# A change to a kernel

A Trainium2 kernel in raw Bass. Each change is traced through the code before it is run; then its result is given, and at the end why.

## The inputs

From the reference program:

~~~python
D_MODEL = 2048
BATCH = 1
SEQ = 256
DEPTH = 1
N_META = 16
GRID_W = 64
Q_BLOCK = 128
HEAD_DIM = 128
MIX_WIDTH = D_MODEL
A_WIDTH = MIX_WIDTH // 2
A_HEADS = A_WIDTH // HEAD_DIM
A_KV_HEADS = 2
A_GROUP = A_HEADS // A_KV_HEADS
B_WIDTH = MIX_WIDTH - A_WIDTH
B_V_DIM = HEAD_DIM
B_QK_DIM = HEAD_DIM // 2
B_HEADS = B_WIDTH // B_V_DIM
ROPE_THETA = 10000.0
NORM_EPS = 1e-6
A_Q_COLS = A_HEADS * HEAD_DIM
A_KV_COLS = A_KV_HEADS * HEAD_DIM
A_GATE_COLS = A_WIDTH
B_QK_COLS = B_HEADS * 2 * B_QK_DIM
B_V_COLS = B_HEADS * B_V_DIM
B_GATE_COLS = B_WIDTH
IN_PROJ_SIZES = (A_Q_COLS, A_KV_COLS, A_KV_COLS, A_GATE_COLS,
                 B_QK_COLS, B_QK_COLS, B_V_COLS, B_GATE_COLS)
IN_PROJ_WIDTH = sum(IN_PROJ_SIZES)
SPLIT_POINTS = tuple(int(c) for c in np.cumsum(IN_PROJ_SIZES)[:-1])
CHUNK = 64
LEFT_CHUNKS = 8
BAND = LEFT_CHUNKS + 1
N_HEADS = 16
HEAD_DIM_2 = 64
ATTN_WIDTH = N_HEADS * HEAD_DIM_2
MAX_REL = 128
POOL_WINDOWS = (2, 4, 8, 16)
EPS = 1e-6
def setup_inputs(seed=0):
    out = dict(first_inputs(seed))
    for name, value in second_inputs(seed + 1).items():
        if name != "x":
            out[name + "_2"] = value
    return out
def setup_inputs(seed=0):
    import zlib
    import numpy as np
    out = dict(_drawn_inputs(seed))
    spreads = {}
    factors = {'q_norm_g': 8.0,
     'k_norm_g': 8.0,
     'lambda_q1': 2.761,
     'lambda_k2': 8.0,
     'subln_g': 3.221,
     'post_norm_g': 3.805,
     'norm_mix_2': 7.481,
     'rel_bias_2': 30.648,
     'pool_scale_2': 8.0,
     'norm_ffn_2': 21.121,
     'norm_final_2': 7.42}
    for name, (base, spread) in spreads.items():
        noise = np.random.default_rng([zlib.crc32(name.encode()), seed]).standard_normal(out[name].shape)
        drawn = base * np.exp(spread * noise) if base else spread * noise
        out[name] = __import__('jax').numpy.asarray(drawn.astype(out[name].dtype))
    for name, factor in factors.items():
        out[name] = (out[name] * factor).astype(out[name].dtype)
    return out
~~~

## The kernel

This version passes the check below. Parts that the changes do not touch are left out, as marked.

~~~python
import numpy as np
import concourse.bass as bass
from concourse import mybir
from concourse.alu_op_type import AluOpType as ALU
F32 = mybir.dt.float32
F32R = mybir.dt.float32r
ACT = mybir.ActivationFunctionType
AX = mybir.AxisListType.X
P = 128
D = 2048
KT = D // P
TOK = 256
TT = TOK // P
META = 16
KEYS = TOK + META
KEY_TILES = ((0, 96), (96, 96), (192, 80))
CW = 512
EPS = 1e-6
# ... lines 19 to 28 left out
W1 = (("qb", 0, 5), ("kb", 0, 7), ("kb", 1, 8), ("vb", 0, 9), ("kva", 0, 2), ("vb", 1, 10), ("qb", 1, 6),
      ("qa", 0, 0), ("qa", 1, 1), ("ga", 0, 3), ("ga", 1, 4), ("gb", 0, 11), ("gb", 1, 12))
KVA = 4
Q_WOUT = len(W1)
# ... lines 33 to 46 left out
def use_of(b, half=0):
# ... lines 48 to 57 left out
XT_PARTS = ((0, 2), (2, 4), (4, 8), (8, 12), (12, 16))
# ... lines 59 to 71 left out
G_X, G_Y, G_H1, G_POOL, G_ATT, G_MERGED, G_H2, G_FF = 0, 8, 16, 24, 28, 32, 40, 48
# ... lines 73 to 78 left out
def dims(ap, *free):
    return bass.AP(tensor=ap.tensor, offset=ap.offset, ap=[list(ap.ap[0])] + [list(f) for f in free])
class Chain:
    def __init__(self, engine, sem):
        self.engine, self.sem, self.n = engine, sem, 0
    def step(self, instruction):
        instruction.then_inc(self.sem, 1)
        self.n = self.n + 1
        return self.n
    def after(self, n):
        self.engine.wait_ge(self.sem, n)
def build(nc, t, out):
    from contextlib import ExitStack
    ctx = ExitStack()
    with ctx:
        base = (nc.sbuf_base + 63) // 64 * 64
        top = [base]
        def place(name, shape, dt=F32, at=None):
            size = 4 * int(np.prod(shape[1:]))
            if at is None:
                at = top[0]
                top[0] = at + (size + 31) // 32 * 32
            return nc.alloc_sbuf_tensor_at(name, shape, dt, offset=at)
        raw = place("raw", [P, 4, 4, CW])
        whi = place("whi", [P, 4, 2, CW], F32R)
        wlo = place("wlo", [P, 4, 2, CW], F32R)
        xres = place("xres", [P, TT, D])
# ... lines 106 to 117 left out
        ident, gcol = start_c[:, 0:P], start_c[:, P:P + 56]
# ... lines 119 to 127 left out
        o_1 = o_r + 2 * 4 * KT * META
        qtb = place("qtb", [P, B_HEADS, TOK], at=o_1)
        ktb = place("ktb", [P, B_HEADS, KEYS], at=o_1 + 8192)
        vb = place("vb", [P, 3, 1024], at=o_1 + 16896)
        qta = place("qta", [P, 8, TOK], at=o_1 + 29184)
        kta = place("kta", [P, 2, KEYS], at=o_1 + 37376)
        va = place("va", [P, 3, 256], at=o_1 + 39552)
        rope = place("rope", [P, 10, P], at=o_1 + 42624)
        dist = place("dist", [P, TT, KEYS], at=o_1 + 47744)
        alibi = place("alibi", [P, 4, KEYS], at=o_1 + 49920)
        junk = place("junk", [P, P], at=o_1 + 54272)
        junk2 = place("junk2", [P, P], at=o_1 + 62656)
        subg = place("subg", [P, P], at=o_1 + 54784)
        tmp = place("tmp", [P, TT, CW], at=o_1 + 55296)
        pbuf3 = place("pbuf3", [P, 2, KEYS], at=o_1 + 59392)
        rbc = place("rbc", [P, KEYS], at=o_1 + 61568)
        grow = place("grow", [P, D], at=o_h)
# ... lines 145 to 151 stand in the diff
        zeros = place("zeros", [P, CW], F32R, at=o_s)
        stgm = place("stgm", [META, CW], at=o_ybuf + 11776)
        lamt = place("lamt", [P, 4, 64], at=o_1 + 39552)
        gq = place("gq", [P, 2, P], at=o_1 + 40576)
        q2t = place("q2t", [P, 8, TOK], at=o_r)
        k2t = place("k2t", [P, 8, TOK], at=o_r + 8192)
        v2 = place("v2", [P, TT, 1024], at=o_r + 16384)
        ya = place("ya", [P, TT, 1024], at=o_r + 24576)
# ... lines 160 to 170 left out
        rbc2 = place("rbc2", [P, TOK], at=o_pt + 4 * 3 * P)
# ... lines 172 to 179 left out
        rbc3 = place("rbc3", [P, TOK], at=o_ybuf + 10240)
# ... lines 181 to 186 left out
        aux = [ctx.enter_context(nc.psum_tensor(f"aux{i}", [P, CW], F32)) for i in range(2)]
# ... lines 188 to 191 left out
        ss = st[:, 0:3]
        lam = st[:, 6:7]
        lsum = st[:, 8:10]
        half = st[:, 12:32]
# ... lines 196 to 204 left out
        def sem(name):
            return ctx.enter_context(nc.semaphore(name))
        raw_in = [sem(f"raw_in{u}") for u in range(4)]
        hi_ready, lo_ready, piece_used = sem("hi_ready"), sem("lo_ready"), sem("piece_used")
        stat_hi, stat_ready = sem("stat_hi"), sem("stat_ready")
        meta_scaled, meta_hi, meta_stat = sem("meta_scaled"), sem("meta_hi"), sem("meta_stat")
        rows_taken = sem("rows_taken")
        aux_ready = sem("aux_ready")
# ... lines 213 to 223 stand in the diff
        turned = sem("turned")
        rbc_ready = sem("rbc_ready")
        scores_ready, biased, negmax, exped, probs = sem("scores_ready"), sem("biased"), sem("negmax"), sem("exped"), sem("probs")
        pt_ready, osq, ovar, attended, y_scaled = sem("pt_ready"), sem("osq"), sem("ovar"), sem("attended"), sem("y_scaled")
        alibi_ready, rope_squares, roped = sem("alibi_ready"), sem("rope_squares"), sem("roped")
        qk_taken = sem("qk_taken")
        silu_a, gated = sem("silu_a"), sem("gated")
        ysq, post_scaled, yvar, yrstd, h1_ready, h1sq, h1var, h1rstd = (
            sem("ysq"), sem("post_scaled"), sem("yvar"), sem("yrstd"), sem("h1_ready"), sem("h1sq"), sem("h1var"),
            sem("h1rstd"))
        mask_set, pooled, gate_b, merged_a, merged = (
            sem("mask_set"), sem("pooled"), sem("gate_b"), sem("merged_a"), sem("merged"))
        gate_a, gate_b_out = sem("gate_a"), sem("gate_b_out")
        gate_b_sum, a_sum, b_sum = sem("gate_b_sum"), sem("a_sum"), sem("b_sum")
        h2_added, h2sq, h2var, h2rstd = sem("h2_added"), sem("h2sq"), sem("h2var"), sem("h2rstd")
        ff_out, ff_silu, ff_gate, ff_up = sem("ff_out"), sem("ff_silu"), sem("ff_gate"), sem("ff_up")
        ff_gate_sum, ff_up_sum = sem("ff_gate_sum"), sem("ff_up_sum")
        down_added, half_added = sem("down_added"), sem("half_added")
        last_sq, last_var, last_rstd, out_ready = sem("last_sq"), sem("last_var"), sem("last_rstd"), sem("out_ready")
        out_gained, out_last = sem("out_gained"), sem("out_last")
        dve_steps, pool_steps, act_steps = sem("dve_steps"), sem("pool_steps"), sem("act_steps")
        block = ctx.enter_context(nc.Block())
        use = {}
        def block_taken(b, half=1):
# ... lines 248 to 261 left out
        def late(pe, q, j, transpose_group, aux_bank, aux_used):
            if q not in LATE or j != 4:
                return
            for s in (LATE[q], LATE[q] + 1):
                if s < G_ATT:
# ... lines 267 to 274 left out
                    done.then_inc(aux_ready, 1)
# ... lines 276 to 344 left out
        def _(pe):
            uses = [0]
            free_at = [None, None]
            def aux_bank():
                b = uses[0] % 2
                if free_at[b] is not None:
                    pe.wait_ge(*free_at[b])
                return aux[b]
            def aux_used(name, free):
                free_at[uses[0] % 2] = free
                use[name] = uses[0] + 1
                uses[0] += 1
            def piece(slot, first, last, banks, stat, kt0):
                for k in range(2):
                    start, stop = first and k == 0, last and k == 1
                    hi, lo = whi[:, slot, k, :], wlo[:, slot, k, :]
# ... lines 361 to 366 left out
            def piece_turned(j, banks, hi_of, lo_of, first=None):
                for k in range(2):
                    kt = 2 * j + k
                    if first is not None:
                        pe.wait_ge(*first[k])
                    for c in range(4):
                        o = banks[c // 2][:, c % 2 * TOK:(c % 2 + 1) * TOK]
                        hi, lo = (w[:, j % 4, k, c * P:(c + 1) * P] for w in (whi, wlo))
# ... lines 375 to 378 left out
            def piece_halved(j, p):
                for k in range(4):
                    kt = 4 * (j % 4) + k
                    for c in range(2):
                        at = 256 * (k % 2) + c * P
                        hi, lo = (w[:, j % 4, k // 2, at:at + P] for w in (whi, wlo))
# ... lines 385 to 389 left out
            def piece_summed(slot, p, both, kt0, tiles=KT):
                for k in range(4):
                    kt = kt0 + k
                    for c in range(2):
                        at = 256 * (k % 2) + c * P
                        hi, lo = (w[:, slot, k // 2, at:at + P] for w in (whi, wlo))
# ... lines 396 to 399 left out
            def back_to_rows(b, half):
# ... lines 401 to 404 left out
                if (b, half) != (KVA, 0):
                    for at, tiles in ((0, KEY_TILES[0:2]), (1, KEY_TILES[2:3])):
# ... lines 407 to 411 left out
                        done.then_inc(aux_ready, 1)
                        aux_used((("rows", "last rows")[at], n), (rows_taken, n + 1))
                    return
                for i in range(TT):
                    for c in range(2):
                        done = nc.tensor.transpose(bank[:, i * 256 + c * P:i * 256 + (c + 1) * P], src[:, c, i * P:(i + 1) * P], ident)
                done.then_inc(aux_ready, 1)
                aux_used(("rows", n), (rows_taken, n + 1))
                bank = aux_bank()
                for c in range(2):
# ... lines 422 to 435 stand in the diff
                return hhi[:, kt, i * P:(i + 1) * P], hlo[:, kt, i * P:(i + 1) * P]
            def y_stat(kt, i):
                hi, lo = (yhi, ylo) if kt < 8 else (hhi, hlo)
                return hi[:, kt, i * P:(i + 1) * P], lo[:, kt, i * P:(i + 1) * P]
            def m_stat(kt, i):
                return mhi[:, kt, i * P:(i + 1) * P], mlo[:, kt, i * P:(i + 1) * P]
            def transpose_group(s, src, kt):
                bank = aux_bank()
# ... lines 444 to 447 left out
                done.then_inc(aux_ready, 1)
# ... lines 449 to 474 left out
            def transpose_probs(n):
                pe.wait_ge(*((probs, n + 1) if is_b(n) else (exped, n + 1)))
                if n < ITEMS1:
                    for i in range(1 if is_b(n) else 2):
# ... lines 479 to 482 left out
                        done.then_inc(aux_ready, 1)
                        aux_used(("pt", n, i), (pt_ready, n + 1))
                else:
# ... lines 486 to 489 left out
                    done.then_inc(aux_ready, 1)
                    aux_used(("pt", n, 0), (pt_ready, n + 1))
            def attend(n):
# ... lines 493 to 509 left out
                done.then_inc(aux_ready, 1)
# ... lines 511 to 522 left out
            def transpose_heads(name, tiles):
# ... lines 524 to 528 left out
                done.then_inc(aux_ready, 1)
# ... lines 530 to 536 left out
            for b in range(Q_WOUT):
                for j in range(8):
                    g = 8 * b + j
                    attention(g)
                    if b == Q_WOUT - 1 and j in (1, 2, 6):
                        k = (1, 2, 6).index(j)
                        pe.wait_ge(gated, (1, 1, 2)[k])
                        transpose_group(G_Y + k, ybuf, 2 * k)
                    prev = b - 1
                    if j == 7 and (b, 0) in BACK:
                        back_to_rows(b, 0)
# ... lines 548 to 557 stand in the diff
                        transpose_heads(("kam", 0), [(stgm[:, k * P:(k + 1) * P], META) for k in range(2)])
                    if what == "qa" and j == 7:
                        pe.wait_ge(roped, 3 + 2 * (prev - 6))
                        head_pair(("t", prev, 0), 0)
                    if b >= 2 and W1[b - 2][0] == "qa" and j == 0:
                        head_pair(("t", b - 2, 1), 2)
                    if b == 0:
                        pe.wait_ge(stat_ready, G_X + j + 1)
# ... lines 566 to 583 left out
            for c in range(4):
                b = Q_WOUT + c
                for j in range(8):
# ... lines 587 to 590 left out
                    if c == 0:
                        pe.wait_ge(stat_ready, G_Y + j + 1)
# ... lines 593 to 710 left out
            for j in range(8):
                m = j // 2
                if j == 0:
                    pe.wait_ge(stat_ready, G_FF + last + 1)
# ... lines 715 to 719 left out
        def _(sp):
            def rows(ap, n):
                return bass.AP(tensor=ap.tensor, offset=0, ap=[[0, P], [1, n]])
            def quad(q, srcs):
                for u in range(4):
                    sp.wait_ge(lo_ready, 8 * (q - 1) + 2 * u + 2)
                    sp.dma_start(raw[:, u], srcs[u].rearrange("(k p) n -> p k n", p=P)).then_inc(raw_in[u], 16)
            def halved_block(q, w, c0):
                for u in range(4):
                    sp.wait_ge(lo_ready, 8 * (q - 1) + 2 * u + 2)
                    src = w[u % 2 * 1024:(u % 2 + 1) * 1024, bass.ds(c0 + u // 2 * 256, 256)]
                    sp.dma_start(raw[:, u].rearrange("p a (b n) -> p (a b) n", n=256),
                                 src.rearrange("(k p) n -> p k n", p=P)).then_inc(raw_in[u], 16)
            def branch_block(q, ws, c0):
                for u in range(4):
                    sp.wait_ge(lo_ready, 8 * (q - 1) + 2 * u + 2)
                    src = ws[u // 2][:, c0 + u % 2 * 256:c0 + (u % 2 + 1) * 256]
                    sp.dma_start(raw[:, u].rearrange("p a (b n) -> p (a b) n", n=256),
                                 src.rearrange("(k p) n -> p k n", p=P)).then_inc(raw_in[u], 16)
# ... lines 739 to 741 left out
                return [w[bass.ds(r0, CW), u * CW:(u + 1) * CW] for u in range(4)]
            w1, w2, wgu, wdn = t["w_in"][0], t["w_in_2"][0], t["w_gate_up_2"][0], t["w_down_2"][0]
            first = [w.rearrange("(k p) n -> p k n", p=P) for w in column_block(w1, W1[0][2] * CW)]
# ... lines 745 to 761 stand in the diff
            sp.dma_start(gq[:, 1, :], rows(t["k_norm_g"], P)).then_inc(consts_in, 16)
# ... lines 763 to 774 stand in the diff
                if Q_W2 + c in SUMMED:
                    halved_block(Q_W2 + c, w2, c * CW)
                else:
                    quad(Q_W2 + c, column_block(w2, c * CW))
                if c == 1:
                    sp.wait_ge(stat_ready, G_Y + 8)
                    sp.dma_start(invc[:], t["invc_t"]).then_inc(poolw_in, 16)
                    sp.dma_start(poolw[:], t["pool_w_2"][0].rearrange("g (k p) e -> p (g k) e", p=P)).then_inc(poolw_in, 16)
# ... lines 783 to 790 left out
            sp.wait_ge(merged, 4)
            sp.dma_start(gfin[:], rows(t["norm_final_2"], D)).then_inc(gfin_in, 16)
# ... lines 793 to 799 left out
            for scaled, n in OUT_ORDER:
                i, c = (OUT_V if scaled == "V" else OUT_S)[n]
                cs = slice(c * CW, (c + 1) * CW)
                sp.wait_ge(out_ready if scaled == "V" else out_last, n + 1)
                sp.dma_start(out[0, i * P:(i + 1) * P, cs], outb[:, i, cs]).then_inc(out_done, 16)
            sp.wait_ge(out_done, 16 * len(OUT_ORDER))
        @block.scalar
        def _(act):
            chain = Chain(act, act_steps)
            def split(q, j):
                g = 8 * q + j
# ... lines 811 to 816 stand in the diff
                    act.wait_ge(raw_in[0], 16)
                if j % 2 == 0:
                    act.wait_ge(raw_in[j // 2], 16 * (q + 1))
                if not isinstance(g, int) or g >= 4:
                    act.wait_ge(piece_used, g - 3)
                nc.scalar.activation(whi[:, j % 4], raw[:, j // 2, 2 * (j % 2):2 * (j % 2) + 2, :], ACT.Copy).then_inc(hi_ready, 1)
            def stat_group(s):
                hi, _, g = stat_home(s)
                if G_MERGED <= s < G_H2:
                    act.wait_ge(merged, (s - G_MERGED) // 2 + 1)
                    nc.scalar.activation(hi, gates[:, 2 * (s - G_MERGED):2 * (s - G_MERGED) + 2, :], ACT.Copy).then_inc(stat_hi, 1)
                    return
                if s < G_Y:
                    act.wait_ge(x_in[XT_PART[s]], 16)
# ... lines 831 to 834 left out
                act.wait_ge(aux_ready, use["stat", s])
                bank = aux[(use["stat", s] - 1) % 2]
                if g is None:
                    nc.scalar.activation(hi, bank[:], ACT.Copy).then_inc(stat_hi, 1)
                else:
                    nc.scalar.activation(hi[:, 0, :], bank[:, 0:TOK], ACT.Copy, scale=gcol[:, g:g + 1])
                    nc.scalar.activation(hi[:, 1, :], bank[:, TOK:CW], ACT.Copy, scale=gcol[:, g + 1:g + 2]).then_inc(stat_hi, 1)
            def attention_early(g):
                n = item_at(g, 7, 6)
                if n is not None:
                    for i in range(2 if is_a(n) else 1):
                        act.wait_ge(aux_ready, use["pt", n, i])
# ... lines 847 to 854 left out
                if n is not None and is_b(n):
                    act.wait_ge(aux_ready, use["o", n])
                    nc.scalar.activation(junk2[:], aux[(use["o", n] - 1) % 2][:, 0:HD], ACT.Square,
                                         accum_out=sm[:, n, 4:5]).then_inc(osq, 1)
            def attention(g):
                b, a = item_at(g, 4, 3), item_at(g, 3)
                n = a if a is not None and is_a(a) else b if b is not None and not is_a(b) else None
                if n is not None:
                    act.wait_ge(negmax, n + 1)
                    for i in range(2):
                        keys = KEYS if n < ITEMS1 else P * (i + 1)
                        e = pslot(n)[:, i, 0:keys]
                        done = nc.scalar.activation(e, sbank[i][:, 0:KEYS] if is_a(n) else e, ACT.Exp,
# ... lines 868 to 873 stand in the diff
            stat_group(G_X)
            def meta_hi_part():
                act.wait_ge(meta_scaled, 1)
                nc.scalar.activation(xhi[:, :, TOK:KEYS], mtmp[:], ACT.Copy).then_inc(meta_hi, 1)
            def block1_side(b, j):
                prev = b - 1
# ... lines 880 to 886 stand in the diff
                        act.wait_ge(roped, 7)
                    if prev >= 11:
                        act.wait_ge(gated, prev - 10)
                    for i in range(TT):
                        done = nc.scalar.activation(dst[:, i, :], acc[use_of(prev) % 2][i][:], ACT.Silu if what == "gb" else ACT.Copy,
                                                    scale=ss[:, i:i + 1])
                    done.then_inc(evicted, 1)
            def take_rows(b, half):
# ... lines 895 to 903 left out
                if (b, half) != (KVA, 0):
                    act.wait_ge(aux_ready, use["rows", n])
                    nc.scalar.activation(dst[0:96, 0:2, :], aux[(use["rows", n] - 1) % 2][0:96, :].rearrange("p (i c) -> p i c", c=256), ACT.Copy)
                    act.wait_ge(aux_ready, use["last rows", n])
                    nc.scalar.activation(dst[0:80, 2, :], aux[(use["last rows", n] - 1) % 2][0:80, 0:256], ACT.Copy).then_inc(rows_taken, 1)
                    return
                act.wait_ge(aux_ready, use["rows", n])
                nc.scalar.activation(dst, aux[(use["rows", n] - 1) % 2][:].rearrange("p (i c) -> p i c", c=256), ACT.Copy)
                act.wait_ge(aux_ready, use["meta rows", n])
                nc.scalar.activation(dst_meta, aux[(use["meta rows", n] - 1) % 2][0:META, 0:256], ACT.Copy).then_inc(rows_taken, 1)
# ... lines 914 to 931 left out
            def take(name, dst, width, done=None):
                act.wait_ge(aux_ready, use[name])
                nc.scalar.activation(dst, aux[(use[name] - 1) % 2][:, 0:width], ACT.Copy).then_inc(done or qk_taken, 1)
# ... lines 935 to 943 left out
            for b in range(Q_WOUT):
                for j in range(8):
                    if b == Q_WOUT - 1 and j in (4, 5):
# ... lines 947 to 949 left out
                    if b == 0 and j == 0:
                        stat_group(G_X + 1)
                    if b == 0 and j in (1, 3, 5):
                        stat_group(G_X + j + 1)
# ... lines 954 to 971 stand in the diff
                    attention(8 * b + j)
                    if b:
                        if j == 1 and (b - 1, 0) in BACK:
# ... lines 975 to 984 left out
            for c in range(4):
                b = Q_WOUT + c
                for j in range(8):
# ... lines 988 to 990 left out
                    if c == 0 and j == 2:
                        block1_side(b, 2)
                        act.dma_start(grow[:], bass.AP(tensor=t["post_norm_g"].tensor, offset=0, ap=[[0, P], [1, D]])).then_inc(grow_in, 16)
# ... lines 994 to 1002 left out
            for c in range(12):
                b = Q_W2 + c
                for j in range(8):
# ... lines 1006 to 1013 left out
                    if c == 0 and j > 2:
                        stat_group(G_H1 + j - 1)
                        if j >= 4:
                            k = j - 4
                            for i in range(TT):
                                act.wait_ge(h1_ready, TT * (k + 1) + i + 1)
                                done = nc.scalar.activation(tmp[:, 0, :], xres[:, i, k * CW:(k + 1) * CW], ACT.Square,
                                                            accum_out=ssx[:, i, k:k + 1])
                                chain.after(chain.step(done)) if (i, k) != (TT - 1, 3) else done.then_inc(h1sq, 1)
# ... lines 1023 to 1132 left out
        def _(dve):
# ... lines 1134 to 1144 left out
            def stat_group(s):
                hi, lo, g = stat_home(s)
# ... lines 1147 to 1225 left out
            def attention_early(g):
                n = item_at(g, 8)
                if n is not None and is_b(n):
                    dve.wait_ge(osq, n + 1)
                    nc.vector.tensor_scalar(sm[:, n, 4:5], sm[:, n, 4:5], 1.0 / HD, EPS, ALU.mult, ALU.add).then_inc(ovar, 1)
# ... lines 1231 to 1245 left out
            def meta_parts():
                dve.wait_ge(metat_in, 16)
                nc.vector.tensor_tensor(mtmp[:], metat[:],
                                        dims(gcol[:, 0:KT], [1, KT], [0, META]), ALU.mult).then_inc(meta_scaled, 1)
# ... lines 1250 to 1270 left out
            def take_scaled(b, dst, r, scale=1.0):
                dve.wait_ge(turned, TURNED[b, 1])
                nc.vector.scalar_tensor_tensor(dst, dst, scale, dims(r, [0, 4], [1, TOK]), ALU.mult, ALU.mult).then_inc(turned, 1)
            def four_tiles(dst, banks):
# ... lines 1275 to 1280 stand in the diff
                    take_scaled(b - 1, qtb[:, 4:8, :], rbc[:, 0:TOK], SCALE_B)
                if j == 6 and b in HALVED:
                    block, half, pieces = b, 0, 8 * b + 4
# ... lines 1284 to 1287 left out
                what, part = W1[block][:2]
# ... lines 1289 to 1300 left out
            for b in range(Q_WOUT):
                for j in range(8):
                    if b == Q_WOUT - 1 and j in (4, 5):
# ... lines 1304 to 1306 left out
                    if b == 0 and j == 0:
                        stat_group(G_X + 1)
                    if b == 0 and j in (1, 3, 5):
                        stat_group(G_X + j + 1)
                        stat_group(G_X + j + 2)
# ... lines 1312 to 1318 stand in the diff
                                                                  ALU.mult, ALU.add, lsum[:, k:k + 1])
# ... lines 1320 to 1326 stand in the diff
                            tab = rope[:, n, :]
                            if n in (0, 1, 4, 5, 6):
                                s = chain.step(nc.vector.tensor_tensor(tab, tab, g, ALU.mult))
                            else:
                                tv = tab.rearrange("p (c s i) -> p c s i", c=2, s=2)
                                gv = g.rearrange("p (c s i) -> p c s i", c=2, s=2)
                                for k in range(2):
# ... lines 1334 to 1344 stand in the diff
                    attention(8 * b + j)
                    if (b, j) in GATE_STEPS:
                        times_gate(GATE_STEPS.index((b, j)))
            def post_scale(b):
                c = b - Q_WOUT
                if c == 0:
                    dve.wait_ge(grow_in, 16)
                    dve.wait_ge(stat_ready, G_Y + 8)
                cs = slice(c * CW, (c + 1) * CW)
                for i in range(TT):
                    dve.wait_ge(ysq, TT * c + i + 1)
# ... lines 1356 to 1360 left out
            def total(src, dst, sem_out, sq, n):
                dve.wait_ge(sq, n)
                chain.after(chain.step(nc.vector.reduce_sum(dst, src, AX)))
                nc.vector.tensor_scalar(dst, dst, 1.0 / D, EPS, ALU.mult, ALU.add).then_inc(sem_out, 1)
# ... lines 1365 to 1381 left out
            def h1_chunk(c0, c1):
                cs = slice(c0, c1)
                for i in range(TT):
                    x = xres[:, i, cs]
                    nc.vector.scalar_tensor_tensor(x, ybuf[:, i, cs], rp[:, i:i + 1], x, ALU.mult, ALU.add).then_inc(h1_ready, 1)
# ... lines 1387 to 1390 left out
            def summed2(c, j):
# ... lines 1392 to 1395 left out
                if j == 3 and Q_W2 + c - 1 in SUMMED:
                    dst, scale = home2(c - 1)
                    take_scaled(Q_W2 + c - 1, dst, rbc2[:], scale)
            for c in range(12):
                b = Q_W2 + c
                for j in range(8):
                    split(b, j)
                    attention_early(8 * b + j)
                    if c == 0 and j == 2:
                        post_scale(b - 1)
                        dve.wait_ge(post_scaled, 4)
                        dve.wait_ge(yrstd, 1)
                        h1_chunk(0, CW // 2)
                        h1_chunk(CW // 2, CW)
                        stat_group(G_H1)
                        stat_group(G_H1 + 1)
                        h1_chunk(CW, 2 * CW)
                    if c == 0 and j > 2:
# ... lines 1414 to 1420 left out
                    if c == 1 and j == 4:
                        dve.wait_ge(rbc_ready, 2)
# ... lines 1423 to 1436 left out
            for c in range(4):
                for half_q in range(2):
                    q = Q_MIX + 2 * c + half_q
                    for j in range(8):
# ... lines 1441 to 1447 left out
                        if half_q == 1 and j == 3:
                            dve.wait_ge(gate_b_sum, 2 * c + 2)
                            nc.vector.tensor_tensor(gate_now[:], gate_now[:], dims(rbc2[:], [0, 4], [1, TOK]), ALU.mult).then_inc(gate_b_out, 1)
# ... lines 1451 to 1461 left out
            def h2_add(c):
                dve.wait_ge(piece_used, 8 * (Q_WO2 + c) + 8)
                x = xres[:, :, c * CW:(c + 1) * CW]
                nc.vector.tensor_tensor(x, pair[(U_WO2 + c) % 2][:], x, ALU.add).then_inc(h2_added, 1)
# ... lines 1466 to 1616 left out
        def _(pool):
            chain = Chain(pool, pool_steps)
            def rsqrt(v):
                shape = v.shape[1]
                return nc.gpsimd.tensor_tensor(v, v, half[0:v.shape[0], 0:shape], ALU.pow)
            def rotate(r, src, rows, heads, table):
# ... lines 1623 to 1644 left out
                nc.gpsimd.tensor_tensor(by_head(src), by_head(t0), dims(rs, [1, heads], [0, HD]), ALU.mult).then_inc(roped, 1)
            def block1(g):
                n = item_at(g, -6)
                if n is not None and is_b(n):
                    if n == 0:
                        pool.wait_ge(consts_in, 80)
# ... lines 1651 to 1654 left out
                if n is not None and is_b(n):
                    pool.wait_ge(ovar, n + 1)
                    r = sm[:, n, 4:5]
                    chain.after(chain.step(rsqrt(r)))
                    pool.wait_ge(attended, n + 1)
                    y = ybuf[:, n % 2, 1024 + n // 2 * HD:1024 + (n // 2 + 1) * HD]
                    nc.gpsimd.tensor_scalar(y, y, r, None, ALU.mult).then_inc(y_scaled, 1)
                b, j = g // 8, g % 8
# ... lines 1663 to 1670 stand in the diff
                    if j == 5:
                        rotate(2, stgm[:, 0:256], META, 2, (6, 9))
                if b and W1[b - 1][0] == "qa" and j in (3, 4):
                    rotate(3 + 2 * (b - 8) + j - 3, stg[:, j - 3, :], P, 4, (j - 3, 2 + j - 3))
            pool.wait_ge(half_set, 1)
            for g in range(8 * Q_WOUT):
                block1(g)
            pool.wait_ge(yvar, 1)
            rsqrt(rp).then_inc(yrstd, 1)
            pool.wait_ge(h1var, 1)
            rsqrt(r2).then_inc(h1rstd, 1)
# ... lines 1682 to 1703 left out
            rsqrt(r3).then_inc(h2rstd, 1)
            with pool.Fori(0, FF_CHUNKS) as i:
                pool.wait_ge(ff_silu, i + 1)
                nc.gpsimd.tensor_tensor(fgate[:], fgate[:], dims(rbc3[:], [0, 4], [1, TOK]), ALU.mult).then_inc(ff_gate, 1)
            pool.wait_ge(last_var, 1)
            rsqrt(r4).then_inc(last_rstd, 1)
def tables():
# ... lines 1711 to 1721 left out
        rope[:len(part), n] = part
    qpos = META + np.arange(TOK).reshape(TT, P).T
    kpos = np.concatenate([META + np.arange(TOK), np.arange(META)])
    dist = np.abs(qpos[:, :, None] - kpos[None, None, :]).astype(f)
# ... lines 1726 to 1732 stand in the diff
    import numpy as np
    from concourse import bacc
    from concourse.bass_utils import run_bass_kernel_spmd
    nc = bacc.Bacc("TRN2", target_bir_lowering=False, num_devices=1)
    arrays = {name: np.ascontiguousarray(inputs[name]) for name in INPUTS}
# ... lines 1738 to 1741 left out
    for name, rows in (("x_t", inputs["x"][0]), ("meta_t", inputs["meta_tokens"])):
# ... lines 1743 to 1749 left out
~~~

## The check

Each version is built for the chip and then run in the instruction-level simulator with its race detector on. The run must end, and the outputs must be finite and agree with the reference within bounds. A version can fail by a data race, a semaphore race, a deadlock, NaN or inf, wrong values, a read of memory that it has not written, or a refusal by the build. The simulator fills memory that was never written with NaN and refuses most reads of bytes that still belong to an earlier tile.

## Change 1, to the kernel above

~~~diff
--- before.py
+++ after.py
@@ -145,7 +145,9 @@
         yhi = place("yhi", [P, 8, TOK], F32R, at=o_1)
         ylo = place("ylo", [P, 8, TOK], F32R, at=o_1 + 8192)
         xt = place("xt", [P, KT, TOK], at=o_ybuf)
-        metax = place("metax", [META, D], at=o_1 + 8192)
+        metasq = place("metasq", [P, KT, META], at=o_1 + 29184)
+        xsum = place("xsum", [P, 2, TOK], at=o_1 + 30208)
+        metasum = place("metasum", [P, META], at=o_1 + 32256)
         metat = place("metat", [P, KT, META], at=o_1 + 37376)
         mtmp = place("mtmp", [P, KT, META], at=o_1 + 38400)
         turn = [place("turn0", [P, 2, KEYS], at=o_ybuf), place("turn1", [P, 2, KEYS], at=o_s)]
@@ -213,11 +215,11 @@
         x_in = [sem(f"x_in{c}") for c in range(len(XT_PARTS))]
         first_in, first_hi, first_lo = sem("first_in"), sem("first_hi"), sem("first_lo")
         xres_in, metat_in = sem("xres_in"), sem("metat_in")
-        meta_in, start_in, ident_in, consts_in = sem("meta_in"), sem("start_in"), sem("ident_in"), sem("consts_in")
+        start_in, ident_in, consts_in = sem("start_in"), sem("ident_in"), sem("consts_in")
         lam_in, grow_in, poolw_in, gfin_in = sem("lam_in"), sem("grow_in"), sem("poolw_in"), sem("gfin_in")
         bias2_in = sem("bias2_in")
         out_done = sem("out_done")
-        squares1, var1, rstd1 = sem("squares1"), sem("var1"), sem("rstd1")
+        squares1, sums1, var1, rows_rstd = sem("squares1"), sem("sums1"), sem("var1"), sem("rows_rstd")
         rope_tables, zeroed, half_set, lam_sums, lam_exp, lam_ready = (
             sem("rope_tables"), sem("zeroed"), sem("half_set"), sem("lam_sums"), sem("lam_exp"), sem("lam_ready"))
         evicted = sem("evicted")
@@ -422,14 +424,29 @@
                     done = nc.tensor.transpose(bank[0:META, c * P:(c + 1) * P], src[:, c, TOK:KEYS], ident)
                 done.then_inc(aux_ready, 1)
                 aux_used(("meta rows", n), (rows_taken, n + 1))
-            def broadcast_r(r, name, meta=False):
+            def sum_squares():
+                bank = aux_bank()
+                minus_half = dims(half[:, 0:1], [0, P])
+                for k in range(2):
+                    pe.wait_ge(sums1, k + 1)
+                    nc.tensor.matmul(bank[:, 0:TOK], minus_half, xsum[:, k, :], start=k == 0, stop=k == 1)
+                pe.wait_ge(sums1, 3)
+                nc.tensor.matmul(bank[:, TOK:KEYS], minus_half, metasum[:], start=True, stop=True).then_inc(aux_ready, 1)
+                aux_used("sumsq", (var1, 1))
+            def rows_of_r():
+                pe.wait_ge(rbc_ready, 1)
+                pe.wait_ge(ident_in, 16)
+                bank = aux_bank()
+                for i in range(TT):
+                    done = nc.tensor.transpose(bank[:, i * P:(i + 1) * P], rbc[:, i * P:(i + 1) * P], ident)
+                done.then_inc(aux_ready, 1)
+                aux_used("rows of r", (rows_rstd, 1))
+            def broadcast_r(r, name):
                 bank = aux_bank()
                 for i in range(TT):
                     done = nc.tensor.matmul(bank[:, i * P:(i + 1) * P], dims(r[:, i:i + 1], [0, P]), ident, start=True, stop=True)
-                if meta:
-                    done = nc.tensor.matmul(bank[:, TOK:KEYS], dims(r[0:META, 2:3], [0, P]), ident[0:META, 0:META], start=True, stop=True)
                 done.then_inc(aux_ready, 1)
-                aux_used(name, (rbc_ready, {"rbc": 1, "rbc2": 2, "rbc3": 3}[name]))
+                aux_used(name, (rbc_ready, {"rbc2": 2, "rbc3": 3}[name]))
             def x_stat(kt, i):
                 return xhi[:, kt, i * P:(i + 1) * P], xlo[:, kt, i * P:(i + 1) * P]
             def h_stat(kt, i):
@@ -548,10 +565,10 @@
                     if j == 4 and (prev, 1) in BACK:
                         back_to_rows(prev, 1)
                     what = W1[prev][0] if b else None
-                    if b == 1 and j == 1:
-                        pe.wait_ge(ident_in, 16)
-                        pe.wait_ge(rstd1, 1)
-                        broadcast_r(ss, "rbc", meta=True)
+                    if b == 1 and j == 2:
+                        sum_squares()
+                    if b == 2 and j == 2:
+                        rows_of_r()
                     if what == "kva" and j == 6:
                         pe.wait_ge(roped, 3)
                         head_pair(("ka", 0), 0)
@@ -745,17 +762,15 @@
             def x_part(c):
                 lo, hi = XT_PARTS[c]
                 sp.dma_start(xt[:, lo:hi, :], t["x_t"][:, lo:hi, :]).then_inc(x_in[c], 16)
-            x_part(0)
-            sp.dma_start(gcol, t["start_c"][:, P:P + 56]).then_inc(start_in, 16)
-            sp.dma_start(raw[:, 0, 0:2], first[0][:, 0:2]).then_inc(first_in, 16)
-            x_part(1)
+            for k in range(2):
+                sp.dma_start(raw[:, 0, k], first[0][:, k]).then_inc(first_in, 16)
             sp.dma_start(raw[:, 0, 2:4], first[0][:, 2:4]).then_inc(raw_in[0], 16)
             for u in range(1, 4):
+                sp.dma_start(raw[:, u], first[u]).then_inc(raw_in[u], 16)
                 x_part(u + 1)
-                sp.dma_start(raw[:, u], first[u]).then_inc(raw_in[u], 16)
             sp.dma_start(metat[:], t["meta_t"]).then_inc(metat_in, 16)
+            halved_block(1, w1, W1[1][2] * CW)
             sp.dma_start(ident, t["start_c"][:, 0:P]).then_inc(ident_in, 16)
-            sp.dma_start(xres[:], t["x"][0].rearrange("(i p) d -> p i d", p=P)).then_inc(xres_in, 16)
             for name, dst in (("rope_t", rope[:]), ("dist_t", dist[:])):
                 sp.dma_start(dst, t[name]).then_inc(consts_in, 16)
             sp.dma_start(gq[:, 0, :], rows(t["q_norm_g"], P)).then_inc(consts_in, 16)
@@ -763,12 +778,14 @@
             sp.dma_start(subg[:], rows(t["subln_g"], P)).then_inc(consts_in, 16)
             for n, name in enumerate(("lambda_q1", "lambda_k1", "lambda_q2", "lambda_k2")):
                 sp.dma_start(lamt[:, n, :], rows(t[name], 64)).then_inc(lam_in, 16)
-            for q in range(1, Q_WOUT):
+            for q in range(2, Q_WOUT):
                 c0 = W1[q][2] * CW
                 if q in HALVED:
                     halved_block(q, w1, c0)
                 else:
                     quad(q, column_block(w1, c0))
+                if q == 3:
+                    sp.dma_start(xres[:], t["x"][0].rearrange("(i p) d -> p i d", p=P)).then_inc(xres_in, 16)
             for c in range(4):
                 quad(Q_WOUT + c, column_block(t["w_out"][0], c * CW))
             for c in range(12):
@@ -811,6 +828,7 @@
                 if isinstance(g, int) and g == 0:
                     act.wait_ge(first_in, 16)
                     nc.scalar.activation(whi[:, 0, 0], raw[:, 0, 0], ACT.Copy).then_inc(first_hi, 1)
+                    act.wait_ge(first_in, 32)
                     nc.scalar.activation(whi[:, 0, 1], raw[:, 0, 1], ACT.Copy).then_inc(hi_ready, 1)
                     return
                 if isinstance(g, int) and g == 1:
@@ -868,6 +886,10 @@
                                                     bias=sm[:, n, i:i + 1], scale=SCALE_A if is_a(n) else 1.0,
                                                     accum_out=sm[:, n, 2 + i:3 + i])
                     done.then_inc(exped, 1)
+            act.dma_start(gcol, t["start_c"][:, P:P + 56]).then_inc(start_in, 16)
+            for c in range(2):
+                lo, hi = XT_PARTS[c]
+                act.dma_start(xt[:, lo:hi, :], t["x_t"][:, lo:hi, :]).then_inc(x_in[c], 16)
             act.wait_ge(half_set, 1)
             nc.scalar.activation(sm[:, 0, :], half[:, 0:5], ACT.Exp)
             act.wait_ge(start_in, 16)
@@ -880,7 +902,7 @@
                 if j == 2 and prev in EVICTED:
                     act.wait_ge(piece_used, 8 * b)
                     if prev == 7:
-                        act.wait_ge(rstd1, 1)
+                        act.wait_ge(rows_rstd, 1)
                     what = W1[prev][0]
                     dst = tmp if prev in (9, 11) else stg
                     if prev == 9:
@@ -954,18 +976,17 @@
                         stat_group(G_X + j + 2)
                     if b == 0 and j == 7:
                         meta_hi_part()
-                    if b == 0 and j == 4:
-                        act.dma_start(metax[:], t["meta_tokens"]).then_inc(meta_in, 16)
-                    if b == 0 and j == 7:
-                        act.wait_ge(meta_in, 16)
-                        nc.scalar.activation(metax[:], metax[:], ACT.Square, accum_out=ss[0:META, 2:3]).then_inc(squares1, 1)
                     if b == 1 and j < 2:
-                        act.wait_ge(xres_in, 16)
-                        nc.scalar.activation((vb, qta)[j][:].rearrange("p a b -> p (a b)")[:, 0:D], xres[:, j, :], ACT.Square,
-                                             accum_out=ss[:, j:j + 1]).then_inc(squares1, 1)
-                    if b == 1 and j == 3:
-                        take("rbc", rbc[:], KEYS, rbc_ready)
-                    if b == 2 and j == 0:
+                        act.wait_ge(stat_ready, G_X + 4 + 4 * j)
+                        y = xt[:, 8 * j:8 * j + 8, :]
+                        nc.scalar.activation(y, y, ACT.Square).then_inc(squares1, 1)
+                    if b == 1 and j == 1:
+                        nc.scalar.activation(metasq[:], metat[:], ACT.Square).then_inc(squares1, 1)
+                    if b == 2 and j == 4:
+                        act.wait_ge(aux_ready, use["rows of r"])
+                        bank = aux[(use["rows of r"] - 1) % 2]
+                        nc.scalar.activation(ss[:, 0:2], dims(bank[:, 0:1], [P, 2]), ACT.Copy).then_inc(rows_rstd, 1)
+                    if b == 4 and j == 0:
                         act.wait_ge(lam_sums, 1)
                         nc.scalar.activation(lsum, lsum, ACT.Exp).then_inc(lam_exp, 1)
                     block1_take_late(b, j)
@@ -1275,6 +1296,8 @@
                 return [(dst[:, c, :], banks[c // 2][:, c % 2 * TOK:(c % 2 + 1) * TOK]) for c in range(4)]
             def turned1(b, j):
                 if b == 1 and j == 3:
+                    dve.wait_ge(aux_ready, use["sumsq"])
+                    nc.vector.tensor_scalar(rbc[:], aux[(use["sumsq"] - 1) % 2][:, 0:KEYS], -2.0 / D, EPS, ALU.mult, ALU.add).then_inc(var1, 1)
                     dve.wait_ge(rbc_ready, 1)
                     take_turned(8, four_tiles(qtb, acc[0]), rbc[:, 0:TOK], SCALE_B)
                 if j == 3 and b - 1 in SUMMED:
@@ -1312,7 +1335,7 @@
                     if b == 0 and j == 7:
                         meta_parts()
                     turned1(b, j)
-                    if b == 1 and j == 5:
+                    if b == 3 and j == 5:
                         dve.wait_ge(lam_in, 64)
                         for k in range(2):
                             done = nc.vector.tensor_tensor_reduce(junk[:, 64 * k:64 * k + 64], lamt[:, 2 * k, :], lamt[:, 2 * k + 1, :], 1.0, 0.0,
@@ -1320,7 +1343,7 @@
                             if k == 0:
                                 s = chain.step(done)
                         done.then_inc(lam_sums, 1)
-                    if b == 1 and j == 6:
+                    if b == 3 and j == 7:
                         dve.wait_ge(consts_in, 80)
                         for n in range(10):
                             g = gq[:, 0 if n < 4 else 1, :]
@@ -1334,11 +1357,13 @@
                                     s = chain.step(nc.vector.tensor_tensor(tv[:, :, k, :], tv[:, :, k, :], gv[:, :, 1 - k, :], ALU.mult))
                         chain.after(s)
                         nc.vector.tensor_scalar(subg[:], subg[:], 1.0 - LAMBDA_INIT, None, ALU.mult).then_inc(rope_tables, 1)
+                    if b == 1 and j in (0, 1):
+                        dve.wait_ge(squares1, j + 1)
+                        nc.vector.reduce_sum(xsum[:, j, :], xt[:, 8 * j:8 * j + 8, :].rearrange("p k t -> p t k"), AX).then_inc(sums1, 1)
                     if b == 1 and j == 1:
                         dve.wait_ge(squares1, 3)
-                        chain.after(chain.step(nc.vector.tensor_scalar(ss[:, 0:2], ss[:, 0:2], 1.0 / D, EPS, ALU.mult, ALU.add)))
-                        nc.vector.tensor_scalar(ss[0:META, 2:3], ss[0:META, 2:3], 1.0 / D, EPS, ALU.mult, ALU.add).then_inc(var1, 1)
-                    if b == 2 and j == 1:
+                        nc.vector.reduce_sum(metasum[:], metasq[:].rearrange("p k t -> p t k"), AX).then_inc(sums1, 1)
+                    if b == 4 and j == 1:
                         dve.wait_ge(lam_exp, 1)
                         chain.after(chain.step(nc.vector.tensor_tensor(lam, lsum[:, 0:1], lsum[:, 1:2], ALU.subtract)))
                         nc.vector.tensor_scalar(lam, lam, LAMBDA_INIT, None, ALU.add).then_inc(lam_ready, 1)
@@ -1663,8 +1688,7 @@
                 if b == 1:
                     if j == 0:
                         pool.wait_ge(var1, 1)
-                        chain.after(chain.step(rsqrt(ss[:, 0:2])))
-                        rsqrt(ss[0:META, 2:3]).then_inc(rstd1, 1)
+                        nc.gpsimd.tensor_tensor(rbc[:], rbc[:], dims(half[:, 0:1], [0, KEYS]), ALU.pow).then_inc(rbc_ready, 1)
                 if b == KVA + 1:
                     if j in (3, 4):
                         rotate(j - 3, stg[:, j - 3, 0:256], P, 2, (4 + j - 3, 7 + j - 3))
@@ -1726,7 +1750,7 @@
     count = np.minimum(np.arange(16)[None, :] + 1, 2 << np.arange(4)[:, None])
     invc = np.broadcast_to((1.0 / count).astype(f), (P, 4, 16)).copy()
     return {"rope_t": rope, "dist_t": dist, "invc_t": invc}
-INPUTS = ("x", "meta_tokens", "w_in", "q_norm_g", "k_norm_g", "lambda_q1", "lambda_k1", "lambda_q2",
+INPUTS = ("x", "w_in", "q_norm_g", "k_norm_g", "lambda_q1", "lambda_k1", "lambda_q2",
           "lambda_k2", "subln_g", "w_out", "post_norm_g", "w_in_2", "pool_w_2",
           "w_branch_a_2", "w_branch_b_2", "w_out_2", "w_gate_up_2", "w_down_2", "norm_final_2")
 def kernel(**inputs):
~~~

### Trace

1. Hunks in order.
- Placement: `metax` goes. `metasq` sits at o_1+29184, `xsum` at +30208, `metasum` at +32256.
- Semaphores: `meta_in` and `rstd1` go; `sums1` and `rows_rstd` come.
- PE: `sum_squares`, `rows_of_r`; the `meta` branch of `broadcast_r` goes; calls at (1,2) and (2,2).
- SP: `raw[:, 0, 0:2]` is loaded by two DMAs on `first_in`; x parts 2 to 4 stay here; `halved_block(1)` moves before `ident`; `xres` moves after q=3.
- ACT: a second `first_in` wait at 32; `gcol` and x parts 0 and 1 are issued here; eviction waits on `rows_rstd`; squares of `xt` and `metat`; a copy into `ss`; lambda exp at (4,0).
- DVE: `rbc` from the sum bank, lambda at (3,5) and (4,1), rope tables at (3,7), reductions at (1,0) and (1,1).
- Pool: pow on `rbc`. Host: `meta_tokens` leaves `INPUTS`.

2. Do the new buffers overlap live data? `metasq` is 16*16*4 = 1024 bytes, 29184..30208. `xsum` is 2048 bytes to 32256, `metasum` 64 bytes to 32320. All lie inside `qta` (29184..37376), whose qa blocks are 7 and 8. `vb` ends at 16896+12288 = 29184, and `metat` starts at 37376. They are disjoint while live.

3. Is `xt` squared before its readers finish? Block 1 step 0 waits `stat_ready` 4, which is four groups of two tiles, xt 0:8. Step 1 waits 8, xt 8:16. The low parts are then made, and DVE makes each only after waiting for `stat_hi`, which ACT's own reads for the high parts raise. `metat` needs `metat_in`: ACT's `meta_scaled` wait follows the DVE wait on `metat_in`. DVE then waits `squares1` 1, 2 and 3, and raises `sums1` to 1, 2 and 3. PE waits for exactly those values.

4. Is the mean right? The stationary operand is -0.5 over all 128 columns, so each output partition holds -0.5 times the sum. DVE multiplies by -2/D and adds EPS. Pool raises to the power `half`, as `rsqrt` did. The bank takes columns 0:256 as one finished two-matmul group, then 256:272 as a one-matmul group. The Trainium skill's PSUM page says `first_mm` clears bits and not data, so the finished sum stays. `half` is ordered for PE through ACT's `half_set` wait, `squares1` and `sums1`.

5. Do the aux banks and waits close in a cycle? PE at (1,2) raises `aux_ready` once for "sumsq". DVE in `turned1(1, 3)` waits for it, writes `rbc` and raises `var1`. Pool at g=8 waits `var1` and raises `rbc_ready`. DVE waits for that next, and PE waits for it only at (2,2). Pool's write is independent of DVE's later steps, so no cycle is printed.

6. Is `ss` correct? The transpose of `rbc[:, i*P:(i+1)*P]` gives out[t, row] = r[t]. `dims(bank[:, 0:1], [P, 2])` takes columns 0 and 128, a [128,2] source for `ss[:, 0:2]`. ACT reads the bank at (2,4) and raises `rows_rstd`; eviction for prev 7 waits on it. `rbc_ready` value 2 comes later from the rbc2 take, behind PE's wait for value 1.

7. Does delaying `ident` or the constants block something? `halved_block(1)` waits `lo_ready` 2, 4, 6, 8, all block-0 splits. Those need x, gcol and the weights, which are issued earlier or on ACT, and `metat` is already issued. `rows_of_r` waits `ident_in` before the printed later transposes. `lamt` and `gq` lie in `va`, which the KVA rows fill from b=5, after DVE's reads at b=3. Where the first attention item needs `lam_ready` lies in left-out lines.

8. `xres`: the removed ACT line `act.wait_ge(xres_in, 16)` carried the order through `squares1` to DVE. `h1_chunk` reads `xres` after waits on `post_scaled`, `yrstd` and those of `post_scale`. No printed line waits on `xres_in` any more. A wait may stand in left-out lines such as 1356 to 1360, so this stays an open risk of a data race and not a finding.

9. `first_in`. SP issues, with nothing between:
`for k in range(2): sp.dma_start(raw[:, 0, k], first[0][:, k]).then_inc(first_in, 16)`.
Both are in flight and each adds 16, for a total of 32. ACT runs `act.wait_ge(first_in, 16)`, then reads `raw[:, 0, 0]`. Must the 16 be the first DMA's? Each covers 128 partitions, so 16 SDMA engines each post +1 per DMA. With engine 15 late on DMA 0, the count can be 15 from DMA 0 plus 1 from DMA 1's engine 0, which is 16. The wait passes with part of `raw[:, 0, 0]` not landed.

10. Could the common SP queue close that? The Trainium skill's DMA page says completion is not FIFO per issuing engine, and that two DMAs in flight on one semaphore let the earlier one's wait pass too soon; it asks for one semaphore per in-flight slot. SP does not wait between the two. The second wait, at 32, is the full total and is sound for `raw[:, 0, 1]`. The first has no other guard. The previous version had one DMA on `first_in`, so its 16 was the full total.

11. Do other shared semaphores have the same shape? `consts_in` has five DMAs and is waited at 80, `lam_in` four at 64. `x_in[c]` has one DMA per part, with parts 0 and 1 from ACT and 2 to 4 from SP. `raw_in[u]` is re-armed only after `lo_ready`. Only `first_in` at 16 is a partial wait.

12. Weighing: the arithmetic and the new buffers hold. The partial wait at 16 is met at the first split, before everything else, and different increments can satisfy it. The missing `xres_in` wait would come much later and depends on unseen lines. The forecast is a semaphore race on `first_in`.

Verdict before the run: it fails with a semaphore race (chance of passing: 22 in 100).

### Result

The version failed with a semaphore race.

~~~text
SemaphoreRace: Activation (I-8480) waits for semaphore $119 first_in >= 16, which can be met by SP (I-7932) (incremented it to 16) and also by SP (I-7933) (incremented it to 32): on hardware the wait may pass after either.
~~~

## Trying a fix

Step 9 found it: I-7932 and I-7933 are SP's two loads of `raw[:, 0, k]`, whose increments take `first_in` to 16 and 32, and I-8480 is ACT's wait at 16. Each load needs its own semaphore; one 32 wait would abandon the early start.

~~~diff
--- before.py
+++ after.py
@@ -215,4 +215,5 @@
         x_in = [sem(f"x_in{c}") for c in range(len(XT_PARTS))]
         first_in, first_hi, first_lo = sem("first_in"), sem("first_hi"), sem("first_lo")
+        second_in = sem("second_in")
         xres_in, metat_in = sem("xres_in"), sem("metat_in")
         start_in, ident_in, consts_in = sem("start_in"), sem("ident_in"), sem("consts_in")
@@ -764,5 +765,5 @@
                 sp.dma_start(xt[:, lo:hi, :], t["x_t"][:, lo:hi, :]).then_inc(x_in[c], 16)
             for k in range(2):
-                sp.dma_start(raw[:, 0, k], first[0][:, k]).then_inc(first_in, 16)
+                sp.dma_start(raw[:, 0, k], first[0][:, k]).then_inc((first_in, second_in)[k], 16)
             sp.dma_start(raw[:, 0, 2:4], first[0][:, 2:4]).then_inc(raw_in[0], 16)
             for u in range(1, 4):
@@ -829,5 +830,5 @@
                     act.wait_ge(first_in, 16)
                     nc.scalar.activation(whi[:, 0, 0], raw[:, 0, 0], ACT.Copy).then_inc(first_hi, 1)
-                    act.wait_ge(first_in, 32)
+                    act.wait_ge(second_in, 16)
                     nc.scalar.activation(whi[:, 0, 1], raw[:, 0, 1], ACT.Copy).then_inc(hi_ready, 1)
                     return
~~~

Each semaphore now receives one DMA's 16, so both ACT waits count a whole load and nothing else. One semaphore more is needed, with the printed total, 102 after the patch, likely within the 256 on the core, of which some are reserved. The larger risk is the one of step 8: no printed line waits for `xres_in`, so a data race on `xres` in `h1_chunk` may have been hidden behind this stop. That leaves the outcome close to even. Chance of passing: 50 in 100.

The patched version passed the check.

The run confirms that one semaphore per load ends the race on `first_in` and that the extra semaphore fits; it was not run on a chip. The patch cures the fault, adds no needless order and gives up no part of the change: the first copy still waits for the first load alone. The try's "Each load needs its own semaphore" is stricter than the rule: one semaphore would also do if SP waited for the first load before it issued the second, but that would hold the second load back. The forecast's possible race on `xres` did not show. No other printed line needs the same mend; the wait on `poolw_in`, with two DMAs, is left out.

## Why change 1 failed

A wait for part of the total that several DMAs in flight add to one semaphore does not say which of them landed. The rule comes from the message and the Trainium skill's DMA page. Before the change, the whole count came from one DMA.

A chip could be harmed: the copy into `whi[:, 0, 0]` could read weights that have not landed. The skill page reports such stale reads on trn2 in another program. For this kernel that is not run.

The trace in hindsight. The forecast was right, and steps 9 and 10 decided it. Step 11's "Only `first_in` at 16 is a partial wait" goes further than the print: `poolw_in` also takes two DMAs, and its wait is left out. Steps 7 and 8 also rested partly on left-out lines.

Step 8 rightly kept the lost `xres_in` wait as an open risk and not a finding. The patched version passed with no printed wait on `xres_in`. The pass also agrees with the sums, buffers and waits of steps 2 to 6, in the simulator only.

To carry over. When one DMA is split into several on the same semaphore, compare every wait with the full total of the DMAs that can be in flight; a consumer that starts after the first part needs either a semaphore of its own or later increments that are ordered after its wait or after the increments it counts. When a block is removed, also list the DMA waits that went with it.
